# A change to a kernel

A Trainium2 kernel in raw Bass. Each change is traced through the code before it is run; then its result is given, and at the end why.

## The inputs

From the reference program:

~~~python
D_MODEL = 1024
BATCH = 1
SEQ = 128
DEPTH = 2
DEC_BATCH = 1
DEC_SEQ = 256
PAST_LEN = 128
GRID_W = 64
HEAD_DIM = 64
DIFF_HEADS = 4
GQA_HEADS = 8
GQA_KV_HEADS = 2
GQA_GROUP = GQA_HEADS // GQA_KV_HEADS
DIFF_WIDTH = DIFF_HEADS * 2 * HEAD_DIM
GQA_WIDTH = GQA_HEADS * HEAD_DIM
KV_WIDTH = GQA_KV_HEADS * HEAD_DIM
MIX_WIDTH = DIFF_WIDTH + GQA_WIDTH
IN_COLS = 3 * DIFF_WIDTH + GQA_WIDTH + 2 * KV_WIDTH
IN_SPLITS = (DIFF_WIDTH, 2 * DIFF_WIDTH, 3 * DIFF_WIDTH,
             3 * DIFF_WIDTH + GQA_WIDTH, 3 * DIFF_WIDTH + GQA_WIDTH + KV_WIDTH)
D_FF = 2816
N_EXPERTS = 8
TOP_K = 2
N_DENSE = (DEPTH + 1) // 2
N_MOE = DEPTH // 2
Q_BLOCK = 128
ROPE_THETA = 10000.0
EPS = 1e-6
DEEPNORM_ALPHA = (2 * DEPTH) ** 0.25
DEEPNORM_BETA = (8 * DEPTH) ** -0.25
kernel_name = "hybrid_diffusion_diffattn_gqa_moe_step"
~~~

The reference program's inputs, by name, type and shape:

~~~text
x_prompt: float32 [1, 128, 1024]
x_sample: float32 [1, 256, 1024]
cache_a_k: float32 [1, 2, 128, 4, 2, 64]
cache_a_v: float32 [1, 2, 128, 4, 128]
cache_b_k: float32 [1, 2, 128, 2, 64]
cache_b_v: float32 [1, 2, 128, 2, 64]
c: float32 [1, 1024]
c_ctx: float32 [1024]
w_ada: float32 [2, 1024, 6144]
b_ada: float32 [2, 6144]
w_in: float32 [2, 1024, 2304]
w_out: float32 [2, 1024, 1024]
diff_lambda: float32 [2, 4, 64]
diff_subln: float32 [2, 128]
qk_norm_gain: float32 [2, 2, 64]
ln_gain: float32 [2, 2, 1024]
ln_bias: float32 [2, 2, 1024]
w_ffn_gate: float32 [1, 1024, 2816]
w_ffn_up: float32 [1, 1024, 2816]
w_ffn_down: float32 [1, 2816, 1024]
w_router: float32 [1, 1024, 8]
w_moe_gate: float32 [1, 8, 1024, 2816]
w_moe_up: float32 [1, 8, 1024, 2816]
w_moe_down: float32 [1, 8, 2816, 1024]
~~~

## The kernel

This version passes the check below. Parts that the changes do not touch are left out, as marked.

~~~python
import math
from contextlib import ExitStack
import numpy as np
import concourse.bass as bass
from concourse import mybir
F32 = mybir.dt.float32
F32R = mybir.dt.float32r
I32 = mybir.dt.int32
ALU = mybir.AluOpType
ACT = mybir.ActivationFunctionType
AX = mybir.AxisListType.X
P = 128
D = 1024
KD = D // P
DEPTH = 2
NT = 3
# ... lines 17 to 30 left out
SCALE = HD ** -0.5
TOKENS = NT * P
# ... lines 33 to 42 left out
C_ID, C_UP, C_ONES = 0, 128, 256
# ... lines 44 to 54 left out
C_END = C_ORDER + 3 * 8
# ... lines 56 to 84 left out
def steps_of(blocks, paired):
    out = []
    for n, (at, sc, role) in enumerate(supers_of(paired)):
# ... lines 88 to 92 left out
        out += halves[0][:1] + small + halves[0][1:] + [q for half in halves[1:] for q in half]
# ... lines 94 to 153 left out
PROJ_HALVES = 14
WEIGHT_PARTS = PROJ_HALVES + 3 * NCH
ACT_PARTS = 8 + 6 + NT
def ada_expands_before(j):
    return [0, 1, 2, 3, 4, 6, 8, 9, 10, 11, 12, 12][j]
def build(nc, x_prompt, x_sample, cache_a_k, cache_a_v, cache_b_k, cache_b_v, c, c_ctx, w_ada,
          b_ada, w_in, w_out, diff_lambda, diff_subln, qk_norm_gain, ln_gain, ln_bias, w_ffn_gate,
          w_ffn_up, w_ffn_down, w_router, w_moe_gate, w_moe_up, w_moe_down, consts,
          y_prompt, y_sample, new_a_k, new_a_v, new_b_k, new_b_v):
    ctx = ExitStack()
    with ctx:
# ... lines 165 to 170 left out
        def sem(name):
            return ctx.enter_context(nc.semaphore(name))
        gu_ring, gu_ring_parts = sb_two("gu_ring", [P, GU_SLOTS, KD * 512])
        d_ring, d_ring_parts = sb_two("d_ring", [P, D_SLOTS, 2 * D])
        cst = sb("cst", [P, C_END])
        x = sb("x", [P, NT, D])
        hT, hT_parts = sb_two("hT", [P, KD, TOKENS])
# ... lines 178 to 187 left out
        mod = sb("mod", [P, 4, KD, 2])
# ... lines 189 to 247 left out
        proj_in_hi = scratch_parts[:, 5632:8704].rearrange("p (k t) -> p k t", k=KD)
        pT = scratch[:, 7168:8704].rearrange("p (s c k) -> p s c k", s=2, c=2)
        hT_all = scratch[:, :].rearrange("p (k t) -> p k t", k=KD)
        hid_e = cst[:, C_IOTA:C_IOTA + 512].rearrange("p (s f) -> p s f", s=2)
        hidT_e = cst[:, C_COS:C_COS + 512].rearrange("p (s f) -> p s f", s=2)
# ... lines 253 to 266 left out
        pick_first = hT[:, :, :].rearrange("p k t -> p (k t)")[:, 0:NT * HALF_SLOTS].rearrange("p (i t) -> p i t", i=NT)
        mixed_end = hT[:, :, :].rearrange("p k t -> p (k t)")[:, 0:D]
        turned = small[:, 0:4 * NE * NE].rearrange("p (n a e) -> p n a e", n=4, a=NE)
        compared = small[:, 4 * NE * NE:6 * NE * NE].rearrange("p (n a e) -> p n a e", n=2, a=NE)
        in_turn = small[:, 6 * NE * NE:7 * NE * NE].rearrange("p (a e) -> p a e", a=NE)
        before = small[:, 7 * NE * NE:8 * NE * NE].rearrange("p (a e) -> p a e", a=NE)
        rope_a = o_flat[:, 0:512]
        rope_b = o_flat[:, 512:1024]
        ffn_w_hi = [qkv_flat_parts[:, 0:6144], scratch_parts[:, 0:6144]]
        ring = ([gu_ring[:, k // 2, 2048 * (k % 2):2048 * (k % 2) + 2048] for k in range(2 * GU_SLOTS)]
                + [d_ring[:, k, :] for k in range(D_SLOTS)] + [qkv_flat[:, 0:2048], qkv_flat[:, 2048:4096]])
        h_hi = qkv_flat_parts[:, 0:NT * D].rearrange("p (i d) -> p i d", i=NT)
        h_lo = qkv_flat_parts[:, 4096:4096 + NT * D].rearrange("p (i d) -> p i d", i=NT)
        y_sb = qkv_flat[:, 4096:4096 + HELD * D].rearrange("p (b d) -> p b d", b=HELD)
        late_rows = y_sb
# ... lines 282 to 288 stand in the diff
        ln_loaded = sem("ln_loaded")
        gu_landed = [sem(f"gu_landed{k}") for k in range(GU_SLOTS)]
        d_landed = [sem(f"d_landed{k}") for k in range(D_SLOTS)]
        stored = sem("stored")
        dve_step = sem("dve_step")
        silu_done = sem("silu_done")
        pads_cleared = sem("pads_cleared")
        ada_mm = sem("ada_mm")
        ada_row_copied = sem("ada_row_copied")
        ada_expanded = sem("ada_expanded")
        ada_exp_copied = sem("ada_exp_copied")
        x_ready = sem("x_ready")
        xT_mm = sem("xT_mm")
        hT_act = sem("hT_act")
        hT_dve = sem("hT_dve")
        qkv_mm = sem("qkv_mm")
# ... lines 305 to 331 left out
        input_hi = sem("input_hi")
        input_lo = sem("input_lo")
# ... lines 334 to 380 left out
        for l in range(DEPTH):
            for j in range(4):
                ada_piece(l, j)
            for n, (c0, w) in enumerate(PIECE_COLS[m] for m in ORDER):
                src = w_in[l].rearrange("(k p) n -> p k n", p=P)[:, :, c0:c0 + w]
                gu_plan.append((("w", src, w), (qkv_mm, 15 * l + 3 * n + 3)))
# ... lines 387 to 415 left out
        def proj_half(l, h):
# ... lines 417 to 420 left out
            hi = out_w_hi if h == PROJ_HALVES - 1 else proj_w_hi[:, h % 3, 0:4 * w]
            return k, gu_ring[:, gu_slot[k], c0:c0 + 4 * w], gu_ring_parts[:, gu_slot[k], c0:c0 + 4 * w], hi
        def ffn_part(q):
            ch, part = divmod(q, 3)
            hi = ffn_w_hi[ch % 2][:, 2048 * part:2048 * part + 2048]
            if part == 2:
                return d_ring[:, ch % D_SLOTS, :], d_ring_parts[:, ch % D_SLOTS, :], hi
            k, c = gu_slot[dense_gu + ch], slice(2048 * part, 2048 * part + 2048)
            return gu_ring[:, k, c], gu_ring_parts[:, k, c], hi
# ... lines 430 to 433 left out
        def expert_loop(eng, at_top, run):
# ... lines 435 to 441 left out
            with nc.body(f"{name}_top", valid_engines=on):
                t = nc.snap(count, min_val=0, max_val=NE - 1)
                variant = eng.value_load(sched[0:1, bass.ds(t + T_KIND, 1)], min_val=0, max_val=last)
                def hint(lo, hi):
                    if lo == hi:
                        ahead.append(eng.mark_branch_hint_location())
                        return
                    mid = (lo + hi) // 2
                    with eng.If(variant < mid + 1):
                        hint(lo, mid)
                    with eng.If(variant > mid):
                        hint(mid + 1, hi)
# ... lines 454 to 472 left out
        def _(sp):
# ... lines 474 to 477 left out
            for k, ((kind, src, w), release) in enumerate(gu_plan):
                slot = gu_slot[k]
                if last_user[slot] is not None:
# ... lines 481 to 545 left out
        def _(pool):
# ... lines 547 to 559 left out
                       (cache_a[:, 0, :], cache_a_k[0, l].rearrange("t h c d -> t (h c d)")),
                       (cache_a[:, 1, :], cache_a_v[0, l].rearrange("t h d -> t (h d)")),
                       (cache_b[:, 0, :], cache_b_k[0, l].rearrange("t h d -> t (h d)")),
                       (cache_b[:, 1, :], cache_b_v[0, l].rearrange("t h d -> t (h d)"))]
                for dst, s in src:
                    pool.dma_start(dst, s).then_inc(params_loaded, 16)
            def load_ln(l, which):
                dst = ln_rows(2 * l + which)
                pool.dma_start(dst[0], ln_gain[l, which].partition_broadcast(P)).then_inc(ln_loaded, 16)
                pool.dma_start(dst[1], ln_bias[l, which].partition_broadcast(P)).then_inc(ln_loaded, 16)
            pool.memset(cond[:, :, :], 0.0).then_inc(pads_cleared, 1)
            pool.memset(bada[:, :], 0.0).then_inc(pads_cleared, 1)
            pool.dma_start(cond_raw[:, 0, :], c_ctx.rearrange("(p k) -> p k", k=KD)).then_inc(cond_loaded, 16)
# ... lines 573 to 581 stand in the diff
                    load_params(0)
                rstds(3, 8)
                rstds(3, 2)
                pool.wait_ge(post_done, 10 * l + 10)
                pool.wait_ge(qkv_copied, 15 * l + 15)
                pool.dma_start(new_a_k[0, l].rearrange("t h c d -> t (h c d)"), qkv[:, 0, AK:AV]).then_inc(stored, 16)
                pool.dma_start(new_a_v[0, l].rearrange("t h d -> t (h d)"), qkv[:, 0, AV:BQ]).then_inc(stored, 16)
                pool.dma_start(new_b_k[0, l].rearrange("t h d -> t (h d)"), qkv[:, 0, BK:BV]).then_inc(stored, 16)
                pool.dma_start(new_b_v[0, l].rearrange("t h d -> t (h d)"), qkv[:, 0, BV:COLS]).then_inc(stored, 16)
                rstds(3, 4)
                if l == 1:
                    for r0 in range(0, ROWS_MAX, P):
                        tall = min(P, ROWS_MAX - r0)
                        pool.dma_start(y_rows[r0:r0 + tall, :].rearrange("r (c f) -> r c f", f=P),
                                       cst[0:tall, C_ONES:C_ONES + P].unsqueeze(1).broadcast_to([tall, KD, P])
# ... lines 597 to 600 left out
                pool.wait_ge(x_ready, 6 * l + 3)
# ... lines 602 to 633 left out
        def _(act):
            def copy_ada_row(l, j):
                a = 12 * l + j
                act.wait_ge(ada_mm, a + 1)
                if j >= 10:
                    dst = gate2_rows[:, j - 10, :]
                    if l:
                        act.wait_ge(ada_expanded, 16)
                else:
                    dst = ada_row[:, :]
                    if a:
                        act.wait_ge(ada_expanded, 16 * l + ada_expands_before(j))
                act.activation(dst, ps[:, piece_bank(l, j), :], ACT.Copy).then_inc(ada_row_copied, 1)
            def split_proj_weight(l, h):
                k, value, _, hi = proj_half(l, h)
# ... lines 649 to 651 left out
                elif h >= 3:
                    if (h - 3) % 2 == 0:
                        act.wait_ge(proj_half_used, 5 * l + (h - 3) // 2 + 1)
                    else:
                        act.wait_ge(qkv_mm, 15 * l + 3 * ((h - 3) // 2) + 3)
                elif l:
                    act.wait_ge(out_mm, 6 * l)
                act.activation(hi, value, ACT.Copy).then_inc(weight_hi, 1)
            def split_ffn_weight(q):
                ch, part = divmod(q, 3)
                value, _, hi = ffn_part(q)
# ... lines 663 to 671 left out
                act.activation(hi, value, ACT.Copy).then_inc(weight_hi, 1)
            def copy_columns(j):
                act.wait_ge(ada_expanded, 16 + j + 1)
                act.activation(mod[:, j // 2, 4 * (j % 2):4 * (j % 2) + 4, :],
                               ps[:, piece_bank(1, j), 0:8].rearrange("p (k a) -> p k a", a=2), ACT.Identity,
                               bias=cst[:, C_ONES:C_ONES + 1] if j >= 2 else 0.0).then_inc(ada_exp_copied, 1)
            def modulate_tile(l, i):
                cd = min(i, 1)
                s, hi = (0, proj_in_hi) if l else (1, ffn_in_hi)
                act.wait_ge(x_turned, NT * l + i + 1)
                act.wait_ge(ada_exp_copied, 20 if l else 12)
                for kc in range(KD):
                    src = ps[:, 2 * i + kc // 4, P * (kc % 4):P * (kc % 4) + P]
                    ins = act.activation(hT[:, kc, P * i:P * i + P], src, ACT.Identity, bias=mod[:, 2 * s, kc, cd:cd + 1],
                                         scale=mod[:, 2 * s + 1, kc, cd:cd + 1])
# ... lines 687 to 701 stand in the diff
                    act.activation(hT[:, kc, 0:P], ps[:, b, 0:P], ACT.Identity,
                                   bias=mod[:, 2 * which, kc, 0:1], scale=mod[:, 2 * which + 1, kc, 0:1])
# ... lines 704 to 712 stand in the diff
                for i in range(NT):
                    q = 15 * l + 3 * place + i
                    act.wait_ge(qkv_mm, q + 1)
                    dst, src = qkv[:, i, c0:c0 + w], ps[:, (3 * place + i) % 4, 0:w]
                    if n == 3:
                        dst = dst.rearrange("p (h g d) -> p g h d", g=GKV, d=HD)
                        src = src.rearrange("p (g h d) -> p g h d", g=GKV, d=HD)
                    act.activation(dst, src, ACT.Copy).then_inc(qkv_copied, 1)
            def copy_qt(l, gs):
                for g in gs:
                    n, i = GROUPS[g]
                    act.wait_ge(qt_mm, NGROUPS * l + g + 1)
                    t0 = P * i
                    dst = {0: qT[:, 0:4, t0:t0 + P], 1: kT[:, 0:4, t0:t0 + P], 3: qT[:, 4:8, t0:t0 + P],
                           4: kT[:, 4:5, t0:t0 + P], "ca": kT[:, 0:4, TOKENS:TOKENS + P],
                           "cb": kT[:, 4:5, TOKENS:TOKENS + P]}[n]
                    m = dst.shape[1]
                    act.activation(dst, ps[:, 4 + g % 4, 0:P * m].rearrange("p (h t) -> p h t", h=m),
                                   ACT.Copy).then_inc(qt_copied, 1)
            def exps(l, v):
# ... lines 733 to 738 left out
                for cc in range(2):
                    ins = act.activation(prob[:, v % 2, cc, 0:nk], ps[:, 2 * (v % 2) + cc, 0:nk], ACT.Exp,
                                         bias=nbias[:, v % 2, cc:cc + 1], scale=SCALE,
                                         accum_out=rsum[:, v % 4, cc:cc + 1])
                ins.then_inc(exp_done, 1)
            def copy_pT(l, v):
# ... lines 745 to 751 left out
                act.activation(pT[:, v % 2, cc, 0:nk], ps[:, 4 + cc, 0:nk], ACT.Copy).then_inc(pT_act, 1)
            def copy_second_gate(l):
                for k in range(12, 16):
                    act.wait_ge(ada_expanded, 16 * l + k + 1)
                    if k == 12:
                        act.wait_ge(var_ready, 15 * l + 12)
                    k4 = k % 4
                    act.activation(gate[:, k4 % 2, 512 * (k4 // 2):512 * (k4 // 2) + 512],
                                   ps[:, 6 + k % 2 if l else k4, :], ACT.Copy).then_inc(ada_exp_copied, 1)
            def copy_hiddenT(s, k, w):
                act.wait_ge(hidT_mm, s + 1)
                dst = (hidT_hi if w == FC else hidT)[:, k % 2, :, :].rearrange("p f t -> p (f t)")[:, 0:w]
                act.activation(dst, ps[:, 6 + k % 2, 0:w], ACT.Copy).then_inc(hidT_copied, 1)
            def silu(s, k, w):
                act.wait_ge(gu_mm, s + 1)
                act.activation(sil[:, k % 2, 0:w], ps[:, 6 + k % 2, 0:w], ACT.Silu).then_inc(sil_ready, 1)
            act.wait_ge(cond_loaded, 32)
            act.wait_ge(pads_cleared, 2)
# ... lines 770 to 782 stand in the diff
                act.wait_ge(params_loaded, 112 * (l + 1))
                act.wait_ge(lam_sums, l + 1)
                act.activation(lam_exp[:, :], lam_sum[:, :], ACT.Exp).then_inc(lam_exps, 1)
                if l:
                    act.wait_ge(stored, 64)
                for n, gs in enumerate(QT_AFTER):
                    if 2 * n + 3 < 10:
                        split_proj_weight(l, 2 * n + 3)
                    if 2 * n + 4 < 10:
                        split_proj_weight(l, 2 * n + 4)
                    copy_qkv(l, n)
                    copy_qt(l, gs)
                for v in range(UNITS + 1):
                    if v < UNITS:
                        exps(l, v)
                    if v < 6 and v % 3 == 2:
                        copy_ada_row(l, 4 + v // 3)
                    if v >= 9 and v % 3 == 0:
                        copy_ada_row(l, 3 + v // 3)
# ... lines 802 to 805 left out
                for i in range(NT):
                    for hf in range(2):
                        act.wait_ge(oT_mm, 6 * l + 2 * i + hf + 1)
                        act.activation(proj_in_hi[:, 4 * hf:4 * hf + 4, P * i:P * i + P],
                                       ps[:, 2 * i + hf, :].rearrange("p (k t) -> p k t", k=4),
                                       ACT.Copy).then_inc(input_hi, 1)
# ... lines 812 to 818 left out
                if l:
                    modulate(l, 1)
                else:
                    silu(0, 0, FC)
                    split_ffn_weight(2)
                    for s in range(1, DENSE + 1):
# ... lines 825 to 831 left out
                        if s == DENSE - 1:
                            copy_ada_row(1, 0)
                    for j in range(4):
                        copy_columns(j)
                        if j < 3:
                            copy_ada_row(1, j + 1)
            act.wait_ge(stored, 128)
            for n, k in enumerate(HALF_ORDER):
                act.wait_ge(hTok_mm, n + 1)
                act.activation(h_hi[:, k // 2, 512 * (k % 2):512 * (k % 2) + 512], ps[:, 1 + k, :],
                               ACT.Copy).then_inc(hTok_hi, 1)
# ... lines 843 to 845 left out
            def columns(base, rest, part):
                act.activation(hT[:, 0:4, 0:P], hT_all[:, 0:4, bass.ds(base, P)], ACT.Copy).then_inc(hTg_act, 1)
                act.activation(hT[:, 0:4, P:WIDEST], hT_all[:, 0:4, bass.ds(rest, WIDEST - P)], ACT.Copy)
                act.activation(hT[:, 0:4, WIDEST:TOKENS], hT_all[:, 0:4, bass.ds(part, TOKENS - WIDEST)],
                               ACT.Copy).then_inc(hTg_rest_act, 1)
            for m in range(0, 16, 2):
# ... lines 852 to 857 left out
                act.activation(hT_all[:, m % KD, HALF_SLOTS * (m // KD):HALF_SLOTS * (m // KD) + HALF_SLOTS], ps[:, GATHER_BANKS[m % 4], 0:HALF_SLOTS],
                               ACT.Copy).then_inc(gather_act, 1)
# ... lines 860 to 865 left out
            def expert(t, ng, tail, partner):
# ... lines 867 to 879 left out
                def copy_turned(k):
# ... lines 881 to 883 left out
                    act.activation(hidT_e[:, k % 2, 0:n], ps[:, 6 + k % 2, 0:n], ACT.Copy).then_inc(
                        hidT_copied, counted_to(k))
                for k in range(len(steps) + 1):
                    if k == len(steps):
                        places = [act.value_load(sched[0:1, bass.ds(t + (at + turns), 1)], min_val=0, max_val=SLOTS_PADDED - w)
                                  for at, w in ((T_BASE, P), (T_REST, WIDEST - P), (T_PART, TOKENS - WIDEST))]
# ... lines 890 to 901 left out
                for n, k in enumerate(sorted(ends)):
# ... lines 903 to 906 left out
                    if kind == 0:
                        ins = act.activation(y_sb[:, b, 0:512], ps[:, bank, :], ACT.Copy)
                    elif kind == 2:
                        ins = act.activation(y_sb[0:64, b, 0:512], ps[0:64, bank, :], ACT.Copy)
                    else:
                        ins = act.activation(y_sb[0:32, b, 0:256], ps[0:32, bank, 0:256], ACT.Copy)
# ... lines 913 to 924 left out
            for i in range(NT):
                act.wait_ge(shift_ready, i + 1)
                act.activation(x[:, i, :], x[:, i, :], ACT.Identity, bias=shift[:, i:i + 1],
                               scale=rstd[:, i:i + 1]).then_inc(normed, 1)
        @block.vector
        def _(dve):
# ... lines 931 to 941 left out
            def copy_expansion(l, k):
                dve.wait_ge(ada_expanded, 16 * l + k + 1)
                if k < 4 or 8 <= k < 12:
                    j = k if k < 4 else k - 2
                    s = j // 2 if j < 4 else j // 2 - 1
                    dst = mod[:, s, 4 * (j % 2):4 * (j % 2) + 4, :]
# ... lines 948 to 950 left out
                    k4 = k % 4
                    ins = dve.tensor_copy(gate[:, k4 % 2, 512 * (k4 // 2):512 * (k4 // 2) + 512], ps[:, 7, :])
                ins.then_inc(ada_exp_copied, 1)
            n_weight, n_input = [0], [0]
            def weight_rest(value, lo, hi):
                n_weight[0] += 1
                dve.wait_ge(weight_hi, n_weight[0])
                dve.tensor_tensor(lo, value, hi.bitcast(F32), ALU.subtract).then_inc(weight_lo, 1)
            def input_rest(dst, value, hi):
                n_input[0] += 1
                dve.wait_ge(input_hi, n_input[0])
                dve.tensor_tensor(dst, value, hi.bitcast(F32), ALU.subtract).then_inc(input_lo, 1)
# ... lines 963 to 971 stand in the diff
                    b = 4 + kc % 2
                    dve.tensor_scalar(hT[:, kc, 0:P], ps[:, b, 0:P], mod[:, 2 * which + 1, kc, 0:1],
# ... lines 974 to 984 stand in the diff
                v4 = qkv[:, i, c0:c0 + w].rearrange("p (h a s d) -> p h a s d", a=2, s=2, d=16)
                ta = rope_a[:, 0:w].rearrange("p (h d) -> p h d", d=HD)
                tb = rope_b[:, 0:w].rearrange("p (h a s d) -> p h a s d", a=2, s=2, d=16)
                cos = cst[:, C_COS + HD * (i - 1):C_COS + HD * i].unsqueeze(1).broadcast_to([P, heads, HD])
                sin = cst[:, C_SIN + HD * (i - 1):C_SIN + HD * i].rearrange("p (a s d) -> p a s d", a=2, s=2)
                dve.tensor_tensor(ta, v, cos, ALU.mult)
                for s in range(2):
                    ins = dve.tensor_tensor(
                        tb[:, :, :, s, :], v4[:, :, :, 1 - s, :],
                        sin[:, :, s, :].unsqueeze(1).broadcast_to([P, heads, 2, 16]), ALU.mult)
                link(ins)
                return dve.tensor_tensor(v, ta, rope_b[:, 0:w].rearrange("p (h d) -> p h d", d=HD), ALU.add)
# ... lines 997 to 1096 left out
            def residual(l, which, source, waits, between=lambda i: None, meanwhile=lambda i: None,
                         tiles=range(NT)):
                e = 2 * l + which
                gain, bias = ln_rows(e)
                dve.wait_ge(ln_loaded, 32 * (e + 1))
                if which:
                    dve.wait_ge(ada_exp_copied, 16 * (l + 1))
                for i in tiles:
# ... lines 1105 to 1117 left out
                    link(dve.tensor_scalar(x[:, i, :], x[:, i, :], mv[:, 0:1], rstd[:, 0:1],
                                           ALU.subtract, ALU.mult))
                    link(dve.tensor_tensor(x[:, i, :], x[:, i, :], gain, ALU.mult))
                    dve.tensor_tensor(x[:, i, :], x[:, i, :], bias, ALU.add).then_inc(x_ready, 1)
                    dve.wait_ge(x_ready, 3 * e + i + 1)
                    between(i)
            def dense_norm(tiles):
                residual(0, 1, lambda i: ps[:, 2 * i:2 * i + 2, :],
                         lambda i: dve.wait_ge(tile_done, i + 1) if i < NT - 1 else dve.wait_ge(chunk_done, NCH),
                         tiles=tiles)
            def ffn_mul(s, k, w):
                dve.wait_ge(sil_ready, s + 1)
                dve.tensor_tensor(hid[:, k % 2, 0:w], sil[:, k % 2, 0:w], ps[:, 6 + k % 2, w:2 * w],
# ... lines 1131 to 1148 stand in the diff
                lam(l)
                weight_rest(*proj_half(l, 3)[1:])
                weight_rest(*proj_half(l, 4)[1:])
                for i in range(NT):
                    post(l, 3, i)
                    weight_rest(*proj_half(l, 5 + i)[1:])
                for i in range(NT):
                    post(l, 4, i)
                for n in range(2):
                    weight_rest(*proj_half(l, 8 + n)[1:])
                    for i in range(1, NT):
                        post(l, n, i)
                for v in range(UNITS + 3):
# ... lines 1162 to 1179 left out
                for i in range(NT):
                    for hf in range(2):
                        part = (slice(None), slice(4 * hf, 4 * hf + 4), slice(P * i, P * i + P))
                        input_rest(hT_parts[part], ps[:, 2 * i + hf, :].rearrange("p (k t) -> p k t", k=4),
                                   proj_in_hi[part])
# ... lines 1185 to 1191 left out
                if l:
                    modulate(l, 1)
# ... lines 1194 to 1225 left out
            low = cst[:, C_LOW:C_LOW + 64]
# ... lines 1227 to 1250 left out
            def first_columns(base):
                dve.tensor_copy(hT[:, 4:8, 0:P], hT_all[:, 4:8, bass.ds(base, P)]).then_inc(hTg_dve, 1)
            def other_columns(rest, part):
                dve.tensor_copy(hT[:, 4:8, P:WIDEST], hT_all[:, 4:8, bass.ds(rest, WIDEST - P)])
                dve.tensor_copy(hT[:, 4:8, WIDEST:TOKENS],
                                hT_all[:, 4:8, bass.ds(part, TOKENS - WIDEST)]).then_inc(hTg_rest_dve, 1)
# ... lines 1257 to 1260 left out
            link(dve.tensor_tensor(levels, ps[:, 0, 64:64 + NE].unsqueeze(2).broadcast_to([P, NE, 11]),
                                   cst[:, C_LEVEL:C_LEVEL + 11].unsqueeze(1).broadcast_to([P, NE, 11]), ALU.is_gt))
# ... lines 1263 to 1279 left out
            for hf in range(2):
                iota = cst[:, C_IOTA:C_IOTA + HALF_SLOTS]
# ... lines 1282 to 1298 left out
            some = cst[:, C_ORDER:C_ORDER + NE]
            order_of = cst[:, C_ORDER + NE:C_ORDER + 2 * NE]
            odd_turn = cst[:, C_ORDER + 2 * NE:C_ORDER + 3 * NE]
# ... lines 1302 to 1365 left out
            dve.tensor_scalar(part_f[:, 0:NE], base_t[:, 0:NE], float(WIDEST), float(SLOTS_PADDED - TOKENS + WIDEST), ALU.add,
# ... lines 1367 to 1413 left out
            def expert(t, ng, tail, partner):
# ... lines 1415 to 1419 left out
                for k, (_, _, sc, b, _) in enumerate(steps):
                    rows, f = step_shape(sc, blocks[b][0])
                    if k == len(steps) - 1:
                        places = [dve.value_load(sched[0:1, bass.ds(t + (at + turns), 1)], min_val=0, max_val=SLOTS_PADDED - w)
                                  for at, w in ((T_BASE, P), (T_REST, WIDEST - P), (T_PART, TOKENS - WIDEST))]
# ... lines 1425 to 1488 left out
        def _(pe):
            def ada_rows(l, j, k, chunks=range(KD)):
                a = 12 * l + j
                if chunks[0] == 0:
# ... lines 1493 to 1497 left out
                    elif a:
                        pe.wait_ge(ada_row_copied, a)
                        pe.wait_ge(ada_exp_copied, 16 * l + ada_expands_before(j))
# ... lines 1501 to 1505 left out
                if chunks[-1] == KD - 1:
                    pe.matmul(ps[3 * CT:3 * CT + 2, piece_bank(l, j), :], cst[:, C_PIECE + 2 * j:C_PIECE + 2 * j + 2], bada[:, :],
                              start=False, stop=True).then_inc(ada_mm, 1)
            def ada_expand(l, k):
                if k < 4 or 8 <= k < 12:
                    j = k if k < 4 else k - 2
                    pe.wait_ge(ada_row_copied, 12 * l + j + 1)
                    for q in range(4):
                        ins = pe.matmul(ps[:, piece_bank(l, j), 2 * q:2 * q + 2], ada_row[:, P * q:P * q + P],
                                        cst[:, C_PART:C_PART + 2], start=True, stop=True)
                else:
                    half, cd = k % 4 // 2, k % 2
                    if k < 8:
                        pe.wait_ge(ada_row_copied, 12 * l + 4 + half + 1)
                        row = ada_row[:, :]
                    else:
                        pe.wait_ge(ada_row_copied, 12 * l + 12)
                        row = gate2_rows[:, half, :]
                    if k < 12 or l:
                        pe.wait_ge(ada_exp_copied, 16 * l + (k if k < 13 else k - 1))
                    ins = pe.matmul(ps[:, 7 if k < 12 else 6 + k % 2 if l else k % 4, :], cst[:, C_SEL + P * cd:C_SEL + P * cd + P], row,
                                    start=True, stop=True)
                ins.then_inc(ada_expanded, 1)
            def turn_x_tile(l, i):
                pe.wait_ge(x_ready, NT * l + i + 1)
                if l and i == 0:
                    pe.wait_ge(ada_exp_copied, 18)
# ... lines 1533 to 1542 stand in the diff
                        pe.wait_ge(hT_dve if kc % 2 else hT_act, 4 * h + kc // 2)
                    for i in range(NT):
                        ins = pe.transpose(ps[:, 4 + kc % 2, P * i:P * i + P], x[:, i, P * kc:P * kc + P], ident)
                    ins.then_inc(xT_mm, 1)
                    if routed and kc >= 2:
                        logits(kc - 2)
                pe.wait_ge(hT_act, 4 * h + 4)
                if routed:
                    logits(KD - 2)
                pe.wait_ge(hT_dve, 4 * h + 4)
                if routed:
                    logits(KD - 1).then_inc(logit_mm, 1)
            def logits(kc):
                for i in range(NT):
                    ins = pe.matmul(ps[:, i, 0:NE], hT[:, kc, P * i:P * i + P], w_rt[:, kc, :],
# ... lines 1558 to 1565 left out
            def project_half(l, h, banks, before, done):
                _, _, lo, hi = proj_half(l, h)
                w = lo.shape[1] // 4
                lo = lo.rearrange("p (k n) -> p k n", k=4)
                hi = hi.rearrange("p (k n) -> p k n", k=4)
                pe.wait_ge(weight_lo, WEIGHT_PARTS * l + h + 1)
                for i in range(NT):
                    before(i)
                    for q in range(4):
                        kc = 4 * (h % 2) + q
                        t = slice(P * i, P * i + P)
                        ins = split_products(ps[:, banks[i], 0:w], proj_in_hi[:, kc, t], hT_parts[:, kc, t], hi[:, q, :],
                                             lo[:, q, :], kc == 0, kc == KD - 1)
                    if h % 2:
                        ins.then_inc(done, 1)
                    elif i == NT - 1:
                        ins.then_inc(proj_half_used, 1)
            def project(l, n):
                def bank_free(i):
# ... lines 1585 to 1595 stand in the diff
                    if (n, i) in POSTS:
                        pe.wait_ge(post_done, 10 * l + POSTS.index((n, i)) + 1)
                    elif n in (0, 1):
                        pe.wait_ge(qkv_copied, 15 * l + 3 * ORDER.index(n) + i + 1)
                    if g >= 4:
                        pe.wait_ge(qt_copied, NGROUPS * l + g - 3)
                    for m in range(1 if n in (4, "cb") else 4):
                        src = {0: qkv[:, i, AQ + P * m:AQ + P * m + P], 1: qkv[:, i, AK + P * m:AK + P * m + P],
                               3: qkv[:, i, BQ + P * m:BQ + P * m + P],
                               4: qkv[:, i, BK:BK + P], "ca": cache_a[:, 0, P * m:P * m + P],
                               "cb": cache_b[:, 0, :]}[n]
                        ins = pe.transpose(ps[:, 4 + g % 4, P * m:P * m + P], src, ident)
                    ins.then_inc(qt_mm, 1)
# ... lines 1609 to 1618 left out
            def turn_p(l, v):
# ... lines 1620 to 1625 left out
                for cc in range(1 if pr < 4 else 2):
                    for kb in range(1 if i == 0 else 3):
                        ins = pe.transpose(ps[:, 4 + cc, P * kb:P * kb + P],
                                           prob[:, v % 2, cc, P * kb:P * kb + P], ident)
# ... lines 1630 to 1651 left out
            def gate_up(s, half):
                ch, i = divmod(s, NT)
                _, lo, hi = ffn_part(3 * ch + half)
                lo = lo.rearrange("p (k n) -> p k n", k=4)
                hi = hi.rearrange("p (k n) -> p k n", k=4)
                t = slice(P * i, P * i + P)
                for q in range(4):
                    kc = 4 * half + q
                    ins = split_products(ps[:, 6 + s % 2, :], ffn_in_hi[:, kc, t], hT_parts[:, kc, t], hi[:, q, :],
                                         lo[:, q, :], kc == 0, kc == KD - 1)
                if half:
                    ins.then_inc(gu_mm, 1)
            def turn_hidden(s, k):
                pe.wait_ge(hid_ready, s + 1)
                for f in range(2):
                    ins = pe.transpose(ps[:, 6 + k % 2, P * f:P * f + P], hid[:, k % 2, P * f:P * f + P], ident)
                ins.then_inc(hidT_mm, 1)
            def down(s):
                ch, i = divmod(s, NT)
                lo, hi = [w.rearrange("p (f n) -> p f n", f=2) for w in ffn_part(3 * ch + 2)[1:]]
                pe.wait_ge(hidT_rest, s + 1)
                for n in range(2):
                    c = slice(512 * n, 512 * n + 512)
                    for f in range(2):
                        ins = split_products(ps[:, 2 * i + n, :], hidT_hi[:, s % 2, f, :], hidT_lo[:, s % 2, f, :],
# ... lines 1677 to 1692 stand in the diff
                pe.wait_ge(params_loaded, 112 * (l + 1))
                for n, gs in enumerate(QT_AFTER):
                    project(l, n)
                    turn_qk(l, gs)
                pe.wait_ge(qkv_copied, 15 * l + 15)
                pe.wait_ge(qt_copied, NGROUPS * (l + 1))
                scores(l, 0)
                for v in range(UNITS + 2):
                    q, r = divmod(v, 3)
                    if v + 1 < UNITS:
                        scores(l, v + 1)
                    if q < 2 and r == 1:
                        ada_rows(l, 4 + q, k0 + 9 + q)
# ... lines 1706 to 1717 left out
                for i in range(NT):
                    for hf in range(2):
                        for m in range(4):
                            ins = pe.transpose(ps[:, 2 * i + hf, P * m:P * m + P],
                                               o[:, i, P * (4 * hf + m):P * (4 * hf + m) + P], ident)
                        ins.then_inc(oT_mm, 1)
                pe.wait_ge(input_lo, (ACT_PARTS + NT if l else 8) + 6)
                pe.wait_ge(weight_lo, WEIGHT_PARTS * l + PROJ_HALVES)
                for i in range(NT):
                    t = slice(P * i, P * i + P)
                    for n in range(2):
                        for kc in range(KD):
                            _, _, lo, hi = proj_half(l, 10 + 2 * n + kc // 4)
                            c = slice(512 * (kc % 4), 512 * (kc % 4) + 512)
                            ins = split_products(ps[:, 2 * i + n, :], proj_in_hi[:, kc, t], hT_parts[:, kc, t], hi[:, c],
# ... lines 1733 to 1736 left out
                if l:
# ... lines 1738 to 1740 left out
                    turn_x(l, 1)
                    pe.wait_ge(ada_exp_copied, 32)
                if l == 0:
                    for s in range(DENSE + 1):
                        ch, i = divmod(s, NT)
                        if s < DENSE:
# ... lines 1747 to 1750 left out
                            if s < NT:
                                pe.wait_ge(input_lo, 14 + s + 1)
# ... lines 1753 to 1769 left out
                        if s == 1:
                            pe.wait_ge(ada_exp_copied, 16)
# ... lines 1772 to 1787 left out
            def turn_back(k):
                i, hf = divmod(k, 2)
                for m in range(4):
                    ins = pe.transpose(ps[:, 1 + k, P * m:P * m + P], hT[:, 4 * hf + m, P * i:P * i + P], ident)
# ... lines 1792 to 1795 left out
            for i in range(NT):
                for b in range(i):
                    pe.matmul(ps[:, 0, 32 + NE * i:32 + NE * i + NE], cst[:, C_ONES:C_ONES + P], chosen[:, b, :],
                              start=(b == 0), stop=False)
                pe.matmul(ps[:, 0, 32 + NE * i:32 + NE * i + NE], cst[:, C_UP:C_UP + P], chosen[:, i, :],
                          start=(i == 0), stop=True)
            for i in range(NT):
                ins = pe.matmul(ps[:, 0, 64:64 + NE], cst[:, C_ONES:C_ONES + P], chosen[:, i, :],
# ... lines 1804 to 1807 left out
            for hf in range(2):
                pe.wait_ge(pick_ready, hf + 1)
                for kc in range(KD):
# ... lines 1811 to 1813 left out
                    for n, i in enumerate((2, 0, 1)):
                        for part in (h_hi, h_lo):
                            if m == 0 and part is h_hi:
                                pe.wait_ge(hTok_lo, (3, 5, 6)[n])
                            ins = pe.matmul(ps[:, GATHER_BANKS[m % 4], 0:HALF_SLOTS], part[:, i, P * kc:P * kc + P],
                                            pick[:, i, HALF_SLOTS * hf:HALF_SLOTS * hf + HALF_SLOTS],
                                            start=(n == 0 and part is h_hi), stop=(n == 2 and part is h_lo))
                    ins.then_inc(gather_mm, 1)
            pe.wait_ge(sched_ready, 1)
            def expert(t, ng, tail, partner):
# ... lines 1824 to 1841 left out
                def gate_up_of(k, half):
# ... lines 1843 to 1847 left out
                    frees_first = k == 1 and half == 0 and ends_super(0)
                    bank = 6 + k % 2
                    for kc in range(4 * half, 4 * half + 4):
# ... lines 1851 to 1855 left out
                        if kind == 0:
                            ins = pe.matmul(ps[:, bank, :].rearrange("p (a f) -> p a f", a=2), hT[:, kc, col:col + P],
                                            wt[:, :, FC * h:FC * h + FC], start=st, stop=sp_)
                        elif kind == 2:
                            f = w // 2
                            for j in range(2):
                                ins = pe.matmul(ps[64 * j:64 * j + 64, bank, 0:2 * f].rearrange("p (a f) -> p a f", a=2),
                                                hT[:, kc, col:col + 64], wt[:, :, f * j:f * j + f],
                                                start=st, stop=sp_)
                                first = first or ins
                        else:
                            for j in range(w // P):
                                ins = pe.matmul(ps[32 * j:32 * j + 32, bank, 0:FC].rearrange("p (a f) -> p a f", a=2),
                                                hT[:, kc, col:col + 32], wt[:, :, P * j:P * j + P],
# ... lines 1870 to 1875 left out
                    if half:
                        ins.then_inc(gu_mm, counted_to(k))
                def turn_of(k):
# ... lines 1879 to 1881 left out
                    for q in range(f // P):
                        ins = pe.transpose(ps[:, 6 + k % 2, P * q:P * q + P], hid_e[:, k % 2, P * q:P * q + P], ident)
# ... lines 1884 to 1926 left out
                for k in range(len(steps) + 1):
# ... lines 1928 to 1930 left out
                    if k == 0 and ng:
                        seen.update(gu_granule(0, 0, kc)[0] for kc in range(KD))
                        continue
# ... lines 1934 to 1946 left out
            def first_step(t, variant):
                with pe.If(variant > 1):
                    pe.wait_ge(hTg_act, t + 1)
                    pe.wait_ge(hTg_dve, t + 1)
                    for kc in range(KD):
# ... lines 1952 to 1955 left out
                        ins = pe.matmul(ps[:, 6, :].rearrange("p (a f) -> p a f", a=2), hT[:, kc, 0:P], wt[:, :, 0:FC],
# ... lines 1957 to 1961 left out
_INS = ["x_prompt", "x_sample", "cache_a_k", "cache_a_v", "cache_b_k", "cache_b_v", "c", "c_ctx", "w_ada",
# ... lines 1963 to 1981 left out
~~~

## The check

Each version is built for the chip and then run in the instruction-level simulator with its race detector on. The run must end, and the outputs must be finite and agree with the reference within bounds. A version can fail by a data race, a semaphore race, a deadlock, NaN or inf, wrong values, a read of memory that it has not written, or a refusal by the build. The simulator fills memory that was never written with NaN and refuses most reads of bytes that still belong to an earlier tile. The race detector takes semaphore waits and drains, with what follows from them, as order. Queue order serves between TensorE's matmuls and transposes, except in the row-tile case below; on another engine it does not order a compute instruction's write after an earlier compute instruction's read, whatever the distance. It also counts as data races, when nothing orders them, two engines on one PSUM bank and 32-partition quadrant, reads included; two matmuls from different row tiles of one tiling mode into one bank and quadrant; and two Pool instructions in which different Q7 cores both read or both write the same 16 partitions, the cores being counted from each operand's start partition. A wait on an engine's compute instruction covers its earlier compute instructions. Most reads of SBUF or PSUM bytes last written under another tensor's name are refused, padding included.

## Change 1, to the kernel above

~~~diff
--- before.py
+++ after.py
@@ -282,7 +282,8 @@
         y_rows = nc.dram_tensor("y_rows", (ROWS_MAX + 4 * P, D), F32, kind="Internal").ap()
         ps = ctx.enter_context(nc.psum_tensor("ps", [P, 8, 512], F32))
         ident = cst[:, C_ID:C_ID + P]
-        first_loaded = sem("first_loaded")
+        consts_loaded = sem("consts_loaded")
+        x_loaded = sem("x_loaded")
         cond_loaded = sem("cond_loaded")
         bada_loaded = sem("bada_loaded")
         params_loaded = sem("params_loaded")
@@ -573,9 +574,9 @@
             pool.dma_start(cond_raw[:, 1, :], c[0].rearrange("(p k) -> p k", k=KD)).then_inc(cond_loaded, 16)
             pool.wait_ge(pads_cleared, 2)
             pool.dma_start(bada[0:12, :], b_ada[0].rearrange("(j n) -> j n", n=512)).then_inc(bada_loaded, 16)
-            pool.dma_start(cst[:, :], consts).then_inc(first_loaded, 16)
-            pool.dma_start(x[:, 0, :], x_prompt[0]).then_inc(first_loaded, 16)
-            pool.dma_start(x[:, 1:3, :], x_sample[0].rearrange("(i p) d -> p i d", p=P)).then_inc(first_loaded, 16)
+            pool.dma_start(cst[:, :], consts).then_inc(consts_loaded, 16)
+            pool.dma_start(x[:, 0, :], x_prompt[0]).then_inc(x_loaded, 16)
+            pool.dma_start(x[:, 1:3, :], x_sample[0].rearrange("(i p) d -> p i d", p=P)).then_inc(x_loaded, 16)
             pool.dma_start(w_rt[:, :, :], w_router[0].rearrange("(k p) e -> p k e", p=P)).then_inc(router_loaded, 16)
             for l in range(DEPTH):
                 if l == 0:
@@ -687,15 +688,25 @@
                 ins.then_inc(modulated, 1)
                 act.wait_ge(modulated, NT * l + i + 1)
                 act.activation(hi[:, :, P * i:P * i + P], hT[:, :, P * i:P * i + P], ACT.Copy).then_inc(input_hi, 1)
+            def modulate_first(half):
+                if half == 0:
+                    act.wait_ge(ada_exp_copied, 3)
+                    act.wait_ge(xT_mm, 4)
+                for kc in range(4 * half, 4 * half + 4):
+                    if half:
+                        act.wait_ge(hT_dve, kc - 3)
+                    else:
+                        c = P * kc
+                        act.activation(hT[:, kc, 0:P], ps[:, 0, c:c + P], ACT.Identity,
+                                       bias=mod[:, 0, kc, 0:1], scale=mod[:, 1, kc, 0:1])
+                        act.activation(hT[:, kc, P:TOKENS].rearrange("p (i t) -> p i t", i=2), ps[:, 1:3, c:c + P],
+                                       ACT.Identity, bias=mod[:, 0, kc, 1:2],
+                                       scale=mod[:, 1, kc, 1:2]).then_inc(hT_act, 1)
+                        act.wait_ge(hT_act, kc + 1)
+                    act.activation(proj_in_hi[:, kc, :], hT[:, kc, :], ACT.Copy).then_inc(input_hi, 1)
             def modulate(l, which):
                 h = l
-                hi = None if which else proj_in_hi
-                for kc in range(KD):
-                    if kc % 2:
-                        if hi is not None:
-                            act.wait_ge(hT_dve, 4 * h + kc // 2 + 1)
-                            act.activation(hi[:, kc, :], hT[:, kc, :], ACT.Copy).then_inc(input_hi, 1)
-                        continue
+                for kc in range(0, KD, 2):
                     act.wait_ge(xT_mm, 8 * h + kc + 1)
                     act.wait_ge(ada_exp_copied, 16 * l + (12 if which else 4))
                     b = 4 + kc % 2
@@ -704,9 +715,6 @@
                     act.activation(hT[:, kc, P:TOKENS], ps[:, b, P:TOKENS], ACT.Identity,
                                    bias=mod[:, 2 * which, kc, 1:2],
                                    scale=mod[:, 2 * which + 1, kc, 1:2]).then_inc(hT_act, 1)
-                    if hi is not None:
-                        act.wait_ge(hT_act, 4 * h + kc // 2 + 1)
-                        act.activation(hi[:, kc, :], hT[:, kc, :], ACT.Copy).then_inc(input_hi, 1)
             def copy_qkv(l, place):
                 n = ORDER[place]
                 c0, w = PIECE_COLS[n]
@@ -770,13 +778,15 @@
             act.activation(cond[:, :, 0:2], cond_raw[:, :, :].rearrange("p a k -> p k a"), ACT.Silu).then_inc(silu_done, 1)
             for l in range(DEPTH):
                 if l == 0:
-                    for j in range(4):
+                    for j in range(3):
                         copy_ada_row(l, j)
+                    modulate_first(0)
+                    copy_ada_row(l, 3)
                 split_proj_weight(l, 0)
+                if l == 0:
+                    modulate_first(1)
                 split_proj_weight(l, 1)
-                if l == 0:
-                    modulate(l, 0)
-                else:
+                if l:
                     for i in range(NT):
                         modulate_tile(1, i)
                 split_proj_weight(l, 2)
@@ -963,9 +973,20 @@
             def tile_rest(l, i):
                 part = (slice(None), slice(None), slice(P * i, P * i + P))
                 input_rest(hT_parts[part], hT[part], (proj_in_hi if l else ffn_in_hi)[part])
+            def modulate_first():
+                dve.wait_ge(ada_exp_copied, 4)
+                dve.wait_ge(xT_mm, KD)
+                for kc in range(4, KD):
+                    c = P * (kc - 4)
+                    dve.tensor_scalar(hT[:, kc, 0:P], ps[:, 4, c:c + P], mod[:, 1, kc, 0:1], mod[:, 0, kc, 0:1],
+                                      ALU.mult, ALU.add)
+                    dve.tensor_scalar(hT[:, kc, P:TOKENS].rearrange("p (i t) -> p i t", i=2), ps[:, 5:7, c:c + P],
+                                      mod[:, 1, kc, 1:2], mod[:, 0, kc, 1:2], ALU.mult, ALU.add).then_inc(hT_dve, 1)
+            def rest_first(half):
+                for q in range(4 * half, 4 * half + 4):
+                    input_rest(hT_parts[:, q, :], hT[:, q, :], proj_in_hi[:, q, :])
             def modulate(l, which):
                 h = l
-                hi = None if which else proj_in_hi
                 dve.wait_ge(ada_exp_copied, 16 * l + (12 if which else 4))
                 for kc in range(1, KD, 2):
                     dve.wait_ge(xT_mm, 8 * h + kc + 1)
@@ -974,11 +995,6 @@
                                       mod[:, 2 * which, kc, 0:1], ALU.mult, ALU.add)
                     dve.tensor_scalar(hT[:, kc, P:TOKENS], ps[:, b, P:TOKENS], mod[:, 2 * which + 1, kc, 1:2],
                                       mod[:, 2 * which, kc, 1:2], ALU.mult, ALU.add).then_inc(hT_dve, 1)
-                    if hi is not None:
-                        for q in ([0] if kc == 1 else [kc - 2, kc - 1]):
-                            input_rest(hT_parts[:, q, :], hT[:, q, :], hi[:, q, :])
-                if hi is not None:
-                    input_rest(hT_parts[:, KD - 1, :], hT[:, KD - 1, :], hi[:, KD - 1, :])
             def rope(i, c0, heads):
                 w = heads * HD
                 v = qkv[:, i, c0:c0 + w].rearrange("p (h d) -> p h d", d=HD)
@@ -1131,18 +1147,20 @@
                                   ALU.mult).then_inc(hid_ready, 1)
             link(dve.memset(neg_half[:, :], -0.5))
             link(dve.memset(var_in[:, :], 1.0))
-            dve.wait_ge(first_loaded, 48)
+            dve.wait_ge(consts_loaded, 16)
             for l in range(DEPTH):
                 if l == 0:
                     for k in range(4):
                         copy_expansion(l, k)
+                    rest_first(0)
+                    modulate_first()
                 weight_rest(*proj_half(l, 0)[1:])
                 if l:
                     tile_rest(1, 0)
+                else:
+                    rest_first(1)
                 weight_rest(*proj_half(l, 1)[1:])
-                if l == 0:
-                    modulate(l, 0)
-                else:
+                if l:
                     tile_rest(1, 1)
                     tile_rest(1, 2)
                 weight_rest(*proj_half(l, 2)[1:])
@@ -1533,10 +1551,17 @@
                 for kc in range(KD):
                     ins = pe.transpose(ps[:, 2 * i + kc // 4, P * (kc % 4):P * (kc % 4) + P], x[:, i, P * kc:P * kc + P], ident)
                 ins.then_inc(x_turned, 1)
+            def turn_first(j):
+                if j == 0:
+                    pe.wait_ge(x_loaded, 32)
+                for kc in (2 * j, 2 * j + 1):
+                    for i in range(NT):
+                        ins = pe.transpose(ps[:, i + 4 * (kc // 4), P * (kc % 4):P * (kc % 4) + P], x[:, i, P * kc:P * kc + P],
+                                           ident)
+                    ins.then_inc(xT_mm, 1)
             def turn_x(l, which):
                 h = l
-                if h:
-                    pe.wait_ge(x_ready, 3 * (2 * l + which))
+                pe.wait_ge(x_ready, 3 * (2 * l + which))
                 routed = l == 1 and which == 1
                 for kc in range(KD):
                     if kc >= 2:
@@ -1585,11 +1610,14 @@
                     q = 3 * n + i
                     if q >= 4:
                         pe.wait_ge(qkv_copied, 15 * l + q - 3)
-                    if l and n == 0:
-                        pe.wait_ge(input_lo, ACT_PARTS + i + 1)
+                    if n == 0:
+                        pe.wait_ge(input_lo, ACT_PARTS + i + 1 if l else 4)
+                def rest_ready(i):
+                    if l == 0 and n == 0:
+                        pe.wait_ge(input_lo, 8)
                 for half in range(2):
                     project_half(l, 2 * n + half, [(3 * n + i) % 4 for i in range(NT)],
-                                 bank_free if half == 0 else lambda i: None, qkv_mm)
+                                 bank_free if half == 0 else rest_ready, qkv_mm)
             def turn_qk(l, gs):
                 for g in gs:
                     n, i = GROUPS[g]
@@ -1677,16 +1705,17 @@
                                              hi[:, f, c], lo[:, f, c], ch == 0 and f == 0, ch == NCH - 1 and f == 1)
                 return ins
             pe.wait_ge(silu_done, 1)
-            pe.wait_ge(first_loaded, 48)
+            pe.wait_ge(consts_loaded, 16)
             for l in range(DEPTH):
                 k0 = first_gu[l]
                 if l == 0:
                     pe.wait_ge(bada_loaded, 16)
                     for j in range(4):
                         ada_rows(l, j, k0 + j)
+                        if j:
+                            turn_first(j - 1)
                         ada_expand(l, j)
-                    turn_x(l, 0)
-                    pe.wait_ge(input_lo, 8)
+                    turn_first(3)
                 else:
                     for i in range(NT):
                         turn_x_tile(1, i)
~~~

### Trace

1. Hunks in order.
- Semaphores: `first_loaded` splits into `consts_loaded` and `x_loaded`.
- Pool: the `cst` DMA increments `consts_loaded`, the two `x` DMAs increment `x_loaded`.
- ACT: new `modulate_first(half)` reads `ps` banks 0 to 2 and `mod`, writes `hT` and `proj_in_hi`, increments `hT_act` and `input_hi`; `modulate` loses its `hi` branch.
- ACT: a second `hi` block leaves `modulate`.
- ACT order, layer 0: rows 0 to 2, `modulate_first(0)`, row 3, split 0, `modulate_first(1)`, split 1.
- DVE: new `modulate_first` reads banks 4 to 6 and writes `hT[:, 4:8]`; new `rest_first`.
- DVE: the `input_rest` calls leave `modulate`.
- DVE order: wait on `consts_loaded`, expansions 0 to 3, `rest_first(0)`, `modulate_first()`, weight 0, `rest_first(1)`, weight 1.
- PE: new `turn_first(j)` writes bank `i + 4*(kc//4)`; the `x_ready` wait in `turn_x` becomes unconditional.
- PE `project`: `input_lo` waits of 4 and 8 in layer 0.
- PE order: `turn_first(j-1)` between `ada_rows(j)` and `ada_expand(j)`, `turn_first(3)` last.

2. Load semaphores. The Trainium skill, page "DMA: Bandwidth & Descriptors", states that a partial count on a semaphore shared by DMAs in flight can be filled by either DMA. `consts_loaded` has one DMA and is waited at 16; `x_loaded` has two and is waited at 32. Both are full totals. Does DVE read `x` without its load? Its printed reads in `residual` follow PE results, and PE has waited `x_loaded` 32 in `turn_first(0)`, so the order carries through.

3. PE stream: rows0, expand0, rows1, turn0 (kc 0,1), expand1, rows2, turn1 (kc 2,3), expand2, rows3, turn2 (kc 4,5), expand3, turn3 (kc 6,7). Banks 0,1,2 receive kc 0 to 3; banks 4,5,6 receive kc 4 to 7; columns are `128*(kc%4)`. `xT_mm` ends at 8, as with the removed `turn_x(0,0)`, so `8*h + kc + 1` in layer 1 still matches.

4. Do the ada pieces share banks with the transposes? `piece_bank` is left out. The transposes leave banks 3 and 7 untouched; the printed lines do not show whether the pieces of layer 0 sit there. One effect is visible: rows1 is now followed by turn0 while ACT copies row 1 under `ada_mm` 2, so a piece in banks 0 to 2 would collide. The point stays undecided.

5. `mod` indices. In `copy_expansion`, `s = j // 2` and the columns are `4*(j%2)` onward: k=0 writes `mod[:,0,0:4]`, k=1 `mod[:,0,4:8]`, k=2 `mod[:,1,0:4]`, k=3 `mod[:,1,4:8]`. ACT half 0 needs k=0 and k=2 and waits `ada_exp_copied` 3. At this stage only DVE increments it, in order, so 3 covers k=2. DVE's k=3 write touches bytes that ACT does not read. DVE `modulate_first` reads its own writes as pointer scalars, and `dve.wait_ge(ada_exp_copied, 4)` orders that read.

6. Deadlock around ACT `modulate_first(0)`. It waits `ada_exp_copied` 3 and `xT_mm` 4. `xT_mm` 4 comes from turn1, before expand2. Expand2 needs `ada_row_copied` 3, given by ACT before it blocks. DVE then copies k=2, reaching 3. PE rows3 waits `ada_row_copied` 3 and `ada_exp_copied` 3, both met. Expand3 waits for row 3, which ACT copies after `modulate_first(0)`, and nothing there needs expand3. The chain resolves.

7. PSUM engine pairs. The Trainium skill, page "PSUM — Partial Sum Buffer", forbids two engines on one bank and quadrant at once, reads included. ACT reads banks 0 to 2 after `xT_mm` 4, when all writes there are done; turn2 and turn3 write banks 4 to 6. DVE reads banks 4 to 6 only after `xT_mm` 8. ACT and DVE use disjoint banks. The strided view `ps[:, 1:3, c:c+P]` steps a whole bank in a later dim within the tensor's row, which is a legal access for both engines.

8. Reuse of banks 0 to 2. `project(0,0)` writes banks 0,1,2 after `input_lo` 4. `input_lo` 4 follows `input_hi` 4, incremented by ACT's copy for kc=3, after every ACT read of these banks. The check lets a wait cover an engine's earlier instructions, which closes this. Banks 4 to 6 are next written by `turn_qk`, after the half-1 wait on `input_lo` 8, which follows DVE's reads.

9. `hT_act` and `hT_dve` counts. ACT adds 4 in half 0 with self-waits 1,2,3,4; DVE adds 4. Each is 4 after layer 0's first stage, as before. The layer 1 waits `4*h + kc//2` give 5,5,6,6,7,7 for kc 2 to 7, then 8, against increments 5 to 8: consistent. ACT half 1 waits `hT_dve` `kc-3` = 1,2,3,4 for kc 4 to 7, matching DVE's order.

10. `input_hi` pairing. ACT increments 1 to 8 for kc 0 to 7. `n_input` counts 1 to 4 in `rest_first(0)` and 5 to 8 in `rest_first(1)`, so q pairs with kc. `input_rest` overwrites `hT_parts[:, q]`, the second view from `sb_two`, only after ACT's copy read `hT[:, q]`. For q 4 to 7 the DVE read of its own `hT` write is ordered through `hT_dve`, ACT's copy and `input_hi`. DVE writes `hT[:, 4:8]` after `rest_first(0)` wrote chunks 0 to 3 under the other name; the bytes are disjoint, and each chunk is written as `hT` before it is read as `hT`. The total stays 8, so `ACT_PARTS` holds.

11. Deadlock in the second half. DVE `rest_first(0)` needs `input_hi` 4, already given before row 3. DVE `modulate_first` needs `xT_mm` 8; turn3 has no wait after expand3. ACT split 0 precedes `modulate_first(1)`; DVE weight 0 needs only split 0, then `rest_first(1)` needs ACT half 1, which needs `hT_dve`, given earlier. PE half 0 needs `weight_lo` 1 and `input_lo` 4, half 1 needs `weight_lo` 2 and `input_lo` 8. The first waits of `split_proj_weight` are left out; their place relative to the rows is unchanged. No cycle appears in the printed lines.

12. Operands of `project_half`. Half 0 reads kc 0 to 3 under `input_lo` 4, half 1 reads kc 4 to 7 under `input_lo` 8. While PE reads chunks 0 to 3, ACT and DVE write chunks 4 to 7 only. `input_lo` has one incrementing engine. The expression `ACT_PARTS + i + 1 if l else 4` keeps the layer 1 value.

13. Removed waits. `turn_x` is now called only as `turn_x(1,1)`, waiting `x_ready` 9 as before. The removed `pe.wait_ge(input_lo, 8)` also guarded the first bank writes of `project`. Bank 3 is first written at q=3 with no `qkv_copied` wait, but after `input_lo` 8, which follows all four `copy_expansion` reads on DVE; even `input_lo` 4 follows them, since `rest_first(0)` comes after k=3. ACT's row 3 read precedes expand3 and so is covered too.

14. Weighing. Counts, pairings and orders all close on printed lines. The riskiest new access is PE's write of banks 0 to 2 in `project(0,0)` after ACT's reads, closed by `pe.wait_ge(input_lo, ... else 4)`. The one open point is the unprinted `piece_bank`, where an overlap would be a PSUM race. On the printed lines the version is expected to pass.

Verdict before the run: it passes the check (chance of passing: 80 in 100).

### Result

The version passed the check. It also gave the right result on a Trainium2 chip.

## Why change 1 passed

A near version failed with a data race:

~~~text
PsumBankConflict: PSUM bank conflict (core 0): DVE READ(ps) and the earlier PE WRITE(ps) both use PSUM bank 4, partitions 0-31, and nothing orders them: the earlier instruction is PE instruction #74 and engine DVE is only synchronized with PE instructions through #70.
Prior Instruction I-14114 :  PE Matmult out=[dt.float32@ps_set+2432:[[4096, 128], [1, 128]]] in=[dt.float32@cst_set:[[1520, 128], [1, 128]], dt.float32@x_set+896:[[3072, 128], [1, 128]]] start_tensor_calc=True stop_tensor_calc=True is_transpose=True tile_size=(128, 128) tile_position=(0, 0) 
[cut]
~~~

From that version to this one:

~~~diff
--- before.py
+++ after.py
@@ -692,9 +692,9 @@
                 if half == 0:
                     act.wait_ge(ada_exp_copied, 3)
+                    act.wait_ge(xT_mm, 4)
                 for kc in range(4 * half, 4 * half + 4):
                     if half:
                         act.wait_ge(hT_dve, kc - 3)
                     else:
-                        act.wait_ge(xT_mm, kc + 1)
                         c = P * kc
                         act.activation(hT[:, kc, 0:P], ps[:, 0, c:c + P], ACT.Identity,
@@ -976,6 +976,6 @@
             def modulate_first():
                 dve.wait_ge(ada_exp_copied, 4)
+                dve.wait_ge(xT_mm, KD)
                 for kc in range(4, KD):
-                    dve.wait_ge(xT_mm, kc + 1)
                     c = P * (kc - 4)
                     dve.tensor_scalar(hT[:, kc, 0:P], ps[:, 4, c:c + P], mod[:, 1, kc, 0:1], mod[:, 0, kc, 0:1],
~~~

The new layout packs four transposed chunks into each bank: `turn_first` writes `ps[:, i + 4 * (kc // 4), ...]` at columns `P * (kc % 4)`. So kc 0 to 3 fill banks 0 to 2, and kc 4 to 7 fill banks 4 to 6. The Trainium skill, page "PSUM — Partial Sum Buffer", states that two engines collide on one bank and quadrant even at disjoint columns. No printed wait of PE holds the later of these writes back for a reader, so a reader must wait for the last of them in its bank. `dve.wait_ge(xT_mm, KD)` and `act.wait_ge(xT_mm, 4)` do that.

The near version waited `kc + 1` per chunk. Its first DVE read of bank 4, at kc=4, waited for `xT_mm` 5 only. After `ada_exp_copied` 4, which follows `ada_expand(0, 3)`, only `turn_first(3)` stays unordered. The message fits: `x_set+896` is kc=7 of tile 0, and `ps_set+2432` is 4*512+384, bank 4. The read is likely `ps[:, 4, 0:128]`, disjoint from those columns; the message does not print it. Message and page agree.

ACT's per-chunk wait was likely harmless: `ada_exp_copied` 3 follows `ada_expand(0, 2)`, which PE issues after `turn_first(1)`. A change of that line alone is not run. The old `modulate` alternated banks `4 + kc % 2` and PE waited on `hT_act` or `hT_dve` before reuse, so per-chunk waits sufficed there.

The trace in hindsight. Step 7 decided it: it applied the bank rule and found that DVE reads banks 4 to 6 only after `xT_mm` 8, the line the near version lacked. Step 14 ranked the rewrite of banks 0 to 2 as riskiest, while the near version's fault lay at the DVE wait of step 7. Step 4 rested on the left-out `piece_bank`; the pass settles that the layer 0 pieces raise no conflict with the transposes under the race detector. Step 11 rested on the left-out first waits of `split_proj_weight`; the run ended, so no cycle arose there.

To carry over. When a change packs several PE outputs into column ranges of one PSUM bank, check that each ACT or DVE read is ordered against every PE write to that bank and quadrant, not only after the write of its own columns.
